# Re-timing the boundary between the input phase and the output projection: spill schedule, block order of the first output slots, engine choice for query and weight moves

A Trainium2 kernel in Tile, reviewed for correctness before it was run.

## The reference

~~~python
import math
import jax, jax.numpy as jnp
from jax import lax
import numpy as np
D_MODEL = 2048
BATCH = 1
SEQ = 1024
DEPTH = 1
N_MIXERS = 3
HEAD_DIM = 64
N_HEADS = D_MODEL // HEAD_DIM
BRANCH = N_HEADS * HEAD_DIM
N_KV_A = N_HEADS // 8
KV_A = N_KV_A * HEAD_DIM
WINDOW = 128
BLOCK = 128
NORM_EPS = 1e-6
NEG = -1e30
A_COLS = BRANCH + 2 * KV_A + BRANCH
B_COLS = 4 * BRANCH
C_COLS = 4 * BRANCH + N_HEADS
kernel_name = "hybrid_swa_stickbreak_fox_trunk"
def _n_layers_of(kind):
    return sum(1 for i in range(DEPTH) if i % N_MIXERS == kind)
def _alibi_slopes(n):
    return jnp.asarray(2.0 ** (-8.0 * np.arange(1, n + 1, dtype=np.float32) / n), dtype=jnp.float32)
def rmsnorm(x, g):
    xf = x.astype(jnp.float32)
    r = lax.rsqrt(jnp.mean(xf * xf, axis=-1, keepdims=True) + NORM_EPS)
    return (xf * r * g.astype(jnp.float32)).astype(x.dtype)
def swa_sink_mixer(h, w_in, sinks):
    B, S, _ = h.shape
    nb = S // BLOCK
    G = N_HEADS // N_KV_A
    q, k, v, z = jnp.split(h @ w_in, [BRANCH, BRANCH + KV_A, BRANCH + 2 * KV_A], axis=-1)
    q = q.reshape(B, nb, BLOCK, N_KV_A, G, HEAD_DIM).astype(jnp.float32)
    k = k.reshape(B, nb, BLOCK, N_KV_A, HEAD_DIM).astype(jnp.float32)
    v = v.reshape(B, nb, BLOCK, N_KV_A, HEAD_DIM).astype(jnp.float32)
    def band(a):
        prev = jnp.concatenate([jnp.zeros_like(a[:, :1]), a[:, :-1]], axis=1)
        return jnp.concatenate([prev, a], axis=2)
    kb, vb = band(k), band(v)
    scores = jnp.einsum('bnqhgd,bnkhd->bnhgqk', q, kb) * (HEAD_DIM ** -0.5)
    qi = jnp.arange(BLOCK)[:, None]
    kj = jnp.arange(2 * BLOCK)[None, :]
    dist = (qi + BLOCK - kj).astype(jnp.float32)
    s_pos = jnp.arange(nb)[:, None, None] * BLOCK - BLOCK + kj[None]
    valid = (dist >= 0) & (dist < WINDOW) & (s_pos >= 0)
    slopes = _alibi_slopes(N_HEADS).reshape(N_KV_A, G)
    scores = scores - slopes[:, :, None, None] * dist
    scores = jnp.where(valid[None, :, None, None], scores, NEG)
    sink = sinks.astype(jnp.float32).reshape(N_KV_A, G)
    sink_col = jnp.broadcast_to(sink[None, None, :, :, None, None], scores.shape[:-1] + (1,))
    p = jax.nn.softmax(jnp.concatenate([scores, sink_col], axis=-1), axis=-1)[..., :-1]
    o = jnp.einsum('bnhgqk,bnkhd->bnqhgd', p, vb).reshape(B, S, BRANCH)
    return o, z
def stick_breaking_mixer(h, w_in):
    B, S, _ = h.shape
    nb = S // BLOCK
    q, k, v, z = jnp.split(h @ w_in, 4, axis=-1)
    q = q.reshape(B, nb, BLOCK, N_HEADS, HEAD_DIM).transpose(1, 0, 3, 2, 4).astype(jnp.float32)
    k = k.reshape(B, S, N_HEADS, HEAD_DIM).astype(jnp.float32)
    v = v.reshape(B, S, N_HEADS, HEAD_DIM).astype(jnp.float32)
    s_pos = jnp.arange(S)
    scale = HEAD_DIM ** -0.5
    def block(args):
        qb, n = args
        t_pos = n * BLOCK + jnp.arange(BLOCK)
        logits = jnp.einsum('bhqd,bshd->bhqs', qb, k) * scale
        before = s_pos[None, :] < t_pos[:, None]
        log_fail = jnp.where(before, jax.nn.log_sigmoid(-logits), 0.0)
        incl = lax.cumsum(log_fail, axis=3, reverse=True)
        suffix = jnp.concatenate([incl[..., 1:], jnp.zeros_like(incl[..., :1])], axis=-1)
        a = jnp.where(before, jnp.exp(jax.nn.log_sigmoid(logits) + suffix), 0.0)
        return jnp.einsum('bhqs,bshd->bqhd', a, v)
    o = lax.map(block, (q, jnp.arange(nb)))
    o = o.transpose(1, 0, 2, 3, 4).reshape(B, S, BRANCH)
    return o, z
def forgetting_mixer(h, w_in, b_f):
    B, S, _ = h.shape
    nb = S // BLOCK
    q, k, v, z, f_logit = jnp.split(h @ w_in, [BRANCH, 2 * BRANCH, 3 * BRANCH, 4 * BRANCH], axis=-1)
    log_f = jax.nn.log_sigmoid(f_logit.astype(jnp.float32) + b_f.astype(jnp.float32))
    cum = lax.cumsum(log_f, axis=1).transpose(0, 2, 1)
    q = q.reshape(B, nb, BLOCK, N_HEADS, HEAD_DIM).transpose(1, 0, 3, 2, 4).astype(jnp.float32)
    cq = cum.reshape(B, N_HEADS, nb, BLOCK).transpose(2, 0, 1, 3)
    k = k.reshape(B, S, N_HEADS, HEAD_DIM).astype(jnp.float32)
    v = v.reshape(B, S, N_HEADS, HEAD_DIM).astype(jnp.float32)
    s_pos = jnp.arange(S)
    scale = HEAD_DIM ** -0.5
    def block(args):
        qb, cqb, n = args
        t_pos = n * BLOCK + jnp.arange(BLOCK)
        logits = jnp.einsum('bhqd,bshd->bhqs', qb, k) * scale + cqb[..., :, None] - cum[:, :, None, :]
        causal = s_pos[None, :] <= t_pos[:, None]
        p = jax.nn.softmax(jnp.where(causal, logits, NEG), axis=-1)
        return jnp.einsum('bhqs,bshd->bqhd', p, v)
    o = lax.map(block, (q, cq, jnp.arange(nb)))
    o = o.transpose(1, 0, 2, 3, 4).reshape(B, S, BRANCH)
    return o, z
def setup_inputs(seed: int = 0) -> dict:
    key = jax.random.key(seed)
    ks = jax.random.split(key, 12)
    n_a, n_b, n_c = _n_layers_of(0), _n_layers_of(1), _n_layers_of(2)
    f32 = jnp.float32
    nrm = jax.random.normal
    return {
        "x": nrm(ks[0], (BATCH, SEQ, D_MODEL), f32),
        "g_pre": 1.0 + 0.02 * nrm(ks[1], (DEPTH, D_MODEL), f32),
        "g_post": 1.0 + 0.02 * nrm(ks[2], (DEPTH, D_MODEL), f32),
        "w_in_a": nrm(ks[3], (n_a, D_MODEL, A_COLS), f32) * D_MODEL ** -0.5,
        "w_out_a": nrm(ks[4], (n_a, BRANCH, D_MODEL), f32) * BRANCH ** -0.5,
        "sinks_a": 0.5 * nrm(ks[5], (n_a, N_HEADS), f32),
        "w_in_b": nrm(ks[6], (n_b, D_MODEL, B_COLS), f32) * D_MODEL ** -0.5,
        "w_out_b": nrm(ks[7], (n_b, BRANCH, D_MODEL), f32) * BRANCH ** -0.5,
        "w_in_c": nrm(ks[8], (n_c, D_MODEL, C_COLS), f32) * D_MODEL ** -0.5,
        "b_f_c": 1.0 + 5.0 * jax.random.uniform(ks[9], (n_c, N_HEADS), f32),
        "w_out_c": nrm(ks[10], (n_c, BRANCH, D_MODEL), f32) * BRANCH ** -0.5,
    }
def reference(x, g_pre, g_post, w_in_a, w_out_a, sinks_a, w_in_b, w_out_b, w_in_c, b_f_c, w_out_c):
    for i in range(DEPTH):
        kind, j = i % N_MIXERS, i // N_MIXERS
        h = rmsnorm(x, g_pre[i])
        if kind == 0:
            o, z = swa_sink_mixer(h, w_in_a[j], sinks_a[j])
            w_out = w_out_a[j]
        elif kind == 1:
            o, z = stick_breaking_mixer(h, w_in_b[j])
            w_out = w_out_b[j]
        else:
            o, z = forgetting_mixer(h, w_in_c[j], b_f_c[j])
            w_out = w_out_c[j]
        y = (o.astype(z.dtype) * jax.nn.silu(z)) @ w_out
        x = x + rmsnorm(y, g_post[i])
    return x
_drawn_inputs = setup_inputs
def setup_inputs(seed=0):
    import zlib
    import numpy as np
    out = dict(_drawn_inputs(seed))
    spreads = {}
    factors = {}
    for name, (base, spread) in spreads.items():
        noise = np.random.default_rng([zlib.crc32(name.encode()), seed]).standard_normal(out[name].shape)
        drawn = base * np.exp(spread * noise) if base else spread * noise
        out[name] = __import__('jax').numpy.asarray(drawn.astype(out[name].dtype))
    for name, factor in factors.items():
        out[name] = (out[name] * factor).astype(out[name].dtype)
    return out
~~~

## The kernel before

This version passed the check below.

~~~python
from contextlib import ExitStack
import numpy as np
import concourse.bass as bass
import concourse.tile as tile
from concourse import mybir
from concourse.masks import make_identity
from concourse._compat import with_exitstack
F32 = mybir.dt.float32
F32R = mybir.dt.float32r
BF16 = mybir.dt.bfloat16
I32 = mybir.dt.int32
U32 = mybir.dt.uint32
AF = mybir.ActivationFunctionType
ALU = mybir.AluOpType
AX = mybir.AxisListType
P = 128
D = 2048
SEQ = 1024
HALF = 512
NB = HALF // P
KC = D // P
NH = 32
HD = 64
NKV = 4
NPAIR = NH // 2
COL_K = D
COL_V = D + NKV * HD
COL_Z = D + 2 * NKV * HD
EPS = 1e-6
BIG = 1e30
QUAD = 4
NQUAD = NH // QUAD
QTR = P // QUAD
WIN = P + QTR
SLOPES = [float(s) for s in 2.0 ** (-8.0 * np.arange(1, QUAD + 1, dtype=np.float32) / NH)]
RAW_BUFS = 4
SPLIT_BUFS = 3
G_BUFS = 4
LOOK_SPLIT = 2
LOOK_W = 3
LO_BUFS = 6
LOOK_DMA = 5
WARM = 8
F_BUFS = 1
SQ_SLOT, FIN_SLOT, FIN_STEP = 12, 10, 7
W_BUFS = 3
PD_BUFS = 4
S_BUFS, O_BUFS = 3, 1
SPILL = 13
OUT_SLOT = 128 + SPILL
QSL, ZSL = ((4, 7), (8, 9)), (11, 15)
SSL, TSL, FSL, VSL = 8, 12, 16, (18, 15)
MOVES = "AADPAADPAADAAADP"
PRE_PARTS = (122, 124, 126)
PIN_FROM = 125
TSL_LAST, VSL_LAST = 14, ((18, 18, 18, 16), (18, 17, 16, 16))
@with_exitstack
def tile_swa_layer(
    ctx: ExitStack,
    tc: tile.TileContext,
    x: bass.AP,
    g_pre: bass.AP,
    g_post: bass.AP,
    w_in: bass.AP,
    w_out: bass.AP,
    sinks: bass.AP,
    out: bass.AP,
):
    nc = tc.nc
    xf = x.rearrange("b s d -> (b s) d")
    of = out.rearrange("b s d -> (b s) d")
    w1 = w_in.rearrange("o k c -> (o k) c")
    w2 = w_out.rearrange("o k c -> (o k) c")
    const = ctx.enter_context(tc.tile_pool(name="const", bufs=1))
    kvp = ctx.enter_context(tc.tile_pool(name="kvp", bufs=1))
    hp = ctx.enter_context(tc.tile_pool(name="hp", bufs=1))
    up = ctx.enter_context(tc.tile_pool(name="up", bufs=1))
    gp = ctx.enter_context(tc.tile_pool(name="gp", bufs=RAW_BUFS))
    sm = ctx.enter_context(tc.tile_pool(name="sm", bufs=4))
    dram = ctx.enter_context(tc.tile_pool(name="dram", bufs=1, space=bass.MemoryType.DRAM))
    ps = ctx.enter_context(tc.tile_pool(name="ps", bufs=2, space=bass.MemoryType.PSUM))
    ident = const.tile([P, P], F32, name="ident")
    make_identity(nc, ident)
    qrows = [slice(QTR * a, QTR * (a + 1)) for a in range(QUAD)]
    setup = tc.tile_pool(name="setup", bufs=1)
    stp = setup.__enter__()
    maskf = stp.tile([P, QTR], F32, name="maskf")
    nc.gpsimd.memset(maskf, 1.0)
    disti = stp.tile([P, P], I32, name="disti")
    for rows in qrows:
        nc.gpsimd.affine_select(
            out=maskf[rows], in_=maskf[rows], pattern=[[1, QTR]], compare_op=ALU.is_gt, fill=0.0, base=0,
            channel_multiplier=-1,
        )
        nc.gpsimd.iota(disti[rows], pattern=[[-1, P]], base=P - QTR, channel_multiplier=1)
    mask = const.tile([P, QTR], U32, name="mask")
    nc.vector.tensor_copy(mask, maskf)
    distb = const.tile([P, P], F32, name="distb")
    nc.vector.tensor_copy(distb, disti)
    nc.vector.scalar_tensor_tensor(
        distb[:, P - QTR :], maskf, float(P), distb[:, P - QTR :], op0=ALU.mult, op1=ALU.add
    )
    for a, rows in enumerate(qrows):
        nc.vector.tensor_scalar(distb[rows], distb[rows], SLOPES[a], None, op0=ALU.mult)
    setup.__exit__(None, None, None)
    big = const.tile([P, 1], F32, name="big")
    nc.vector.memset(big, BIG)
    mhalf = const.tile([P, 1], F32, name="mhalf")
    nc.vector.memset(mhalf, -0.5)
    sinks_all = const.tile([P, NQUAD, QUAD], F32, name="sinks_all")
    nsink = const.tile([P, NQUAD], F32, name="nsink")
    ssp = const.tile([P, 2, NB, 4], F32, name="ssp")
    r2 = const.tile([P, 2, NB], F32, name="r2")
    ssx = const.tile([P, NB, 4], F32, name="ssx")
    rcol = const.tile([P, NB], F32, name="rcol")
    rhalf = const.tile([P, NB], F32, name="rhalf")
    rrow = const.tile([P, HALF], F32, name="rrow")
    ssx1 = const.tile([P, NB, 4], F32, name="ssx1")
    rcol1 = const.tile([P, NB], F32, name="rcol1")
    gcol = const.tile([P, KC], F32, name="gcol")
    k_x = kvp.tile([P, NKV, 2, 5, P], F32R, tag="k", name="k_x")
    v_n = kvp.tile([P, 5, NKV, P], F32R, tag="vn", name="v_n")
    v_s = kvp.tile([P, NB, NKV, P], F32R, tag="vs", name="v_s")
    nc.gpsimd.memset(v_n[:, 0, :, :].bitcast(F32), 0.0)
    nc.gpsimd.memset(k_x[:, :, :, 0, :].bitcast(F32), 0.0)
    y_dram = dram.tile([HALF, D], F32, name="y_dram")
    def rsqrt(dst, ss, rest=EPS):
        n = dst.shape[1]
        v = sm.tile([P, n], F32, tag="rs_v", name="rs_v")
        nc.vector.tensor_scalar(v, ss, 1.0 / D, rest, op0=ALU.mult, op1=ALU.add)
        r0 = sm.tile([P, n], F32, tag="rs_r", name="rs_r")
        nc.gpsimd.tensor_tensor(r0, v, mhalf.broadcast_to([P, n]) if n > 1 else mhalf, op=ALU.pow)
        w = sm.tile([P, n], F32, tag="rs_w", name="rs_w")
        nc.vector.scalar_tensor_tensor(w, r0, -0.5, r0, op0=ALU.mult, op1=ALU.mult)
        nc.vector.tensor_tensor(w, w, v, op=ALU.mult)
        nc.vector.scalar_tensor_tensor(dst, w, 1.5, r0, op0=ALU.add, op1=ALU.mult)
    def src_in(col, g):
        return w1[g * 512 : (g + 1) * 512, col : col + P].rearrange("(k p) c -> p k c", p=P)
    def src_v(g):
        return w1[g * 256 : (g + 1) * 256, COL_V : COL_V + 256].rearrange("(k p) c -> p k c", p=P)
    def src_out(c, k):
        return w2[k * P : (k + 1) * P, c * 512 : (c + 1) * 512]
    stream = []
    for half in range(2):
        for g in range(8):
            stream.append((src_v(g), 2, "v", ("v", g)))
        for t in range(2):
            for g in range(4):
                stream.append((src_in(COL_K + t * P, g), 4, "k", ("k", t, g)))
        for p in range(0, NPAIR, 2):
            for col in (p * P, (p + 1) * P, COL_Z + p * P, COL_Z + (p + 1) * P):
                for g in range(4):
                    stream.append((src_in(col, g), 4, "in", ("in", col, g)))
        for c in range(3 if half else 4):
            for k in range(KC):
                stream.append((src_out(c, k), 1, "out", ("out", c, k)))
                if half and c and k % 2:
                    kl = 8 * (c - 1) + k // 2
                    stream.append((src_out(3, kl), 1, kl, ("out", 3, kl)))
    state = {"dma": 0, "split": 0, "use": 0, "part": 0, "take": 0, "pin": False}
    raws, splits = {}, {}
    wl = []
    kept = {}
    def lo_tile():
        return gp.tile([P, 512], F32R, tag="g_lo", name="g_lo", bufs=LO_BUFS)
    def pump_dma(limit):
        while state["dma"] < min(limit, len(stream)):
            i = state["dma"]
            src, nk, kind, key = stream[i]
            raw = gp.tile([P, 512], F32, tag="raw", name="raw")
            nc.sync.dma_start(raw.rearrange("p (k c) -> p k c", k=nk) if nk > 1 else raw, src)
            lo = None
            if key in kept:
                lo = wl[1][:, kind, :] if isinstance(kind, int) else lo_tile()
                nc.sync.dma_start(lo.bitcast(F32), kept[key])
            raws[i] = (raw, lo)
            state["dma"] += 1
    def pump_split(limit):
        while state["split"] < min(limit, len(stream)):
            i = state["split"]
            pump_dma(i + 1)
            raw, lo = raws.pop(i)
            kind, key = stream[i][2:]
            if isinstance(kind, int):
                hi = wl[0][:, kind, :]
            else:
                hi = gp.tile([P, 512], F32R, tag="g_hi", name="g_hi", bufs=G_BUFS)
            nc.scalar.copy(hi, raw)
            if lo is None:
                lo = lo_tile()
                nc.vector.tensor_tensor(lo, raw, hi.bitcast(F32), op=ALU.subtract)
                kept[key] = dram.tile([P, 512], F32, name=f"lo{i}")
                nc.sync.dma_start(kept[key], lo.bitcast(F32))
            splits[i] = (hi, lo)
            state["split"] += 1
    def next_granule(look_split=LOOK_W, look_dma=LOOK_DMA):
        while isinstance(stream[state["use"]][2], int):
            state["use"] += 1
        i = state["use"]
        state["use"] += 1
        pump_split(i + 1 + look_split)
        pump_dma(i + 1 + look_dma)
        return splits.pop(i)
    def x_src(half, c0, c1):
        return xf[half * HALF : (half + 1) * HALF, c0:c1].rearrange("(b p) c -> p b c", p=P)
    def x_transpose(xs, k, h):
        pt = ps.tile([P, NB, P], F32, tag="o" if k % 4 == 3 else "s", name="pt_x", bufs=O_BUFS if k % 4 == 3 else S_BUFS)
        for b in range(NB):
            nc.tensor.transpose(pt[:, b, :], xs[:, b, :], ident)
        pt = pt.rearrange("p b t -> p (b t)")
        nc.scalar.activation(h[0][:, k, :], pt, AF.Copy, scale=gcol[:, k : k + 1])
        nc.vector.scalar_tensor_tensor(
            h[1][:, k, :], pt, gcol[:, k : k + 1], h[0][:, k, :].bitcast(F32), op0=ALU.mult, op1=ALU.subtract
        )
    def x_square(xs, c, junks, pin):
        for b in range(NB):
            acc = ssx[:, b, c : c + 1]
            if b < 2:
                pin(nc.scalar.activation(junks[0], xs[:, b, :], AF.Square, accum_out=acc))
            else:
                pin(
                    nc.vector.tensor_tensor_reduce(
                        out=junks[1], in0=xs[:, b, :], in1=xs[:, b, :], scale=1.0, scalar=0.0,
                        op0=ALU.mult, op1=ALU.add, accum_out=acc,
                    )
                )
    def x_scales(ss, r):
        ms = sm.tile([P, NB], F32, tag="ms", name="ms")
        nc.vector.tensor_reduce(ms, ss, axis=AX.X, op=ALU.add)
        rsqrt(r, ms)
    def x_row(r, dst):
        pt = ps.tile([P, NB, P], F32, tag="o", name="pt_r", bufs=O_BUFS)
        for b in range(NB):
            nc.tensor.transpose(pt[:, b, :], r[:, b : b + 1].broadcast_to([P, P]), ident)
        nc.scalar.copy(dst, pt.rearrange("p b t -> p (b t)"))
    def broadcast_row(dst, row):
        nc.sync.dma_start(dst, row.broadcast_to([P, dst.shape[1]]))
    def v_evac(pv, b, half):
        src = pv.rearrange("p (k d) -> p k d", d=HD)
        r = 0.5 if half else rhalf[:, b : b + 1]
        vh = v_n[:, b + 1, :, 0:HD]
        nc.scalar.activation(vh, src, AF.Copy, scale=r)
        nc.vector.scalar_tensor_tensor(
            v_n[:, b + 1, :, HD:P], src, r, vh.bitcast(F32), op0=ALU.mult, op1=ALU.subtract
        )
        nc.gpsimd.tensor_copy(v_s[0:HD, b], v_n[HD:P, b].bitcast(F32))
        nc.gpsimd.tensor_copy(v_s[HD:P, b], v_n[0:HD, b + 1].bitcast(F32))
    def v_diff(pool, kv):
        y = pool.tile([P, 2, NB, P], F32R, tag="vy", name="v_y", bufs=1)
        d = pool.tile([P, NB, P], F32, tag="vd", name="v_d", bufs=1)
        nc.gpsimd.tensor_tensor(
            d, v_n[:, 0:NB, kv, :].bitcast(F32), v_n[:, 1 : NB + 1, kv, :].bitcast(F32), op=ALU.subtract
        )
        nc.gpsimd.tensor_tensor(d[:, :, 0:HD], d[:, :, 0:HD], d[:, :, HD:P], op=ALU.add)
        for i, rows in enumerate((slice(0, HD), slice(HD, P))):
            src = d[rows, :, 0:HD]
            yh, yl = y[rows, i, :, 0:HD], y[rows, i, :, HD:P]
            nc.gpsimd.tensor_copy(yh, src)
            nc.gpsimd.tensor_tensor(yl, src, yh.bitcast(F32), op=ALU.subtract)
            other = slice(HD, P) if i == 0 else slice(0, HD)
            nc.gpsimd.tensor_copy(y[other, i], y[rows, i].bitcast(F32))
        return y
    def k_evac(pk, t, half):
        k32 = pk
        if not half:
            k32 = gp.tile([P, 512], F32, tag="tmp", name="k32", bufs=1)
            nc.vector.tensor_tensor(k32, pk, rrow, op=ALU.mult)
        pk3 = k32.rearrange("p (b j) -> p b j", j=P)
        for i in range(2):
            kv = 2 * t + i
            src = pk3[i * HD : (i + 1) * HD]
            here, there = slice(i * HD, (i + 1) * HD), slice((1 - i) * HD, (2 - i) * HD)
            kh, kl = k_x[here, kv, 0, 1:5, :], k_x[here, kv, 1, 1:5, :]
            nc.scalar.copy(kh, src)
            nc.vector.tensor_copy(k_x[there, kv, 0, 1:5, :], kh.bitcast(F32))
            nc.vector.tensor_tensor(kl, src, kh.bitcast(F32), op=ALU.subtract)
            nc.vector.tensor_copy(k_x[there, kv, 1, 1:5, :], kl.bitcast(F32))
    def passes(gr, h):
        return ((gr[0], h[0]), (gr[1], h[0]), (gr[0], h[1]))
    def mm(*args, **kw):
        ins = nc.tensor.matmul(*args, **kw)
        if state["pin"]:
            tc.keep_in_program_order(ins)
    def in_slot(acc, h, g, fresh, done):
        gr = next_granule()
        for i in range(4):
            k = g * 4 + i
            for j, (w, hh) in enumerate(passes(gr, h)):
                mm(
                    acc,
                    lhsT=w[:, i * P : (i + 1) * P],
                    rhs=hh[:, k, :],
                    start=fresh and i == 0 and j == 0,
                    stop=done and i == 3 and j == 2,
                )
    def att_scores(a, half, b, s, e):
        i = a["quad"]
        kv = i // 2
        s_ps = ps.tile([P, 512], F32, tag="s", name="s_ps", bufs=S_BUFS)
        s3 = s_ps[:, 0 : 2 * WIN].rearrange("p (l c) -> p l c", c=WIN)
        if s == 0 and e == 0:
            a["t", b] = a["pool"].tile([P, 2, 2, P + 1], F32, tag="t", name="t", bufs=2)
            a["m", b] = sm.tile([P, 2, 2], F32, tag="m", name="m")
            a["den", b] = sm.tile([P, 2, 2], F32, tag="den", name="den")
            nc.gpsimd.tensor_copy(
                a["t", b][:, :, :, P : P + 1], nsink[:, i : i + 1].unsqueeze(2).unsqueeze(3).broadcast_to([P, 2, 2, 1])
            )
        t, m, den = a["t", b][:, s, e], a["m", b][:, s, e : e + 1], a["den", b][:, s, e : e + 1]
        q0 = (2 * s + e) * QTR
        mm(
            s3,
            lhsT=a["q", b // 2][:, 4 * (b % 2) + 2 * s + e, :, :].rearrange("p a i -> p (a i)"),
            rhs=k_x[:, kv].rearrange("p l b j -> p l (b j)")[:, :, b * P + q0 : b * P + q0 + WIN],
            start=True,
            stop=True,
        )
        if half == 0 and b == 0:
            if P - q0 > QTR:
                nc.vector.memset(s3[:, 0, QTR : P - q0], BIG)
            nc.vector.copy_predicated(s3[:, 0, P:], mask, big.broadcast_to([P, QTR]))
        else:
            nc.vector.copy_predicated(s3[:, :, P:], mask.unsqueeze(1).broadcast_to([P, 2, QTR]), s3[:, :, 0:QTR])
        nc.vector.scalar_tensor_tensor(t[:, 0:P], distb, 2.0 ** -i, s3[:, 1, QTR:], op0=ALU.mult, op1=ALU.add)
        nc.vector.tensor_tensor_reduce(
            out=t[:, 0:P],
            in0=s3[:, 0, QTR:],
            in1=t[:, 0:P],
            scale=1.0,
            scalar=nsink[:, i : i + 1],
            op0=ALU.add,
            op1=ALU.min,
            accum_out=m,
        )
        nc.scalar.activation(t, t, AF.Exp, bias=m, scale=-1.0, accum_out=den)
    def att_transpose(a, half, b, fast):
        pool = a["pool"]
        t, den = a.pop(("t", b)), a.pop(("den", b))
        rec = sm.tile([P, 2, 2], F32, tag="rec", name="rec")
        nc.vector.reciprocal(rec, den)
        wb = 2 if half else W_BUFS
        w = pool.tile([P, QUAD, 2, 2, QTR], F32, tag="w", name="w", bufs=wb)
        for e, dst, src, n in ((0, 0, QTR, 3), (0, 3, 0, 1), (1, 0, 0, 4)):
            if half:
                nc.vector.tensor_tensor(
                    w[:, dst : dst + n, :, e, :].rearrange("p g s i -> p s g i"),
                    t[:, :, e, src : src + n * QTR].rearrange("p s (g i) -> p s g i", i=QTR),
                    rec[:, :, e : e + 1].unsqueeze(3).broadcast_to([P, 2, n, QTR]),
                    op=ALU.mult,
                )
                continue
            for s in range(2):
                nc.scalar.activation(
                    w[:, dst : dst + n, s, e, :],
                    t[:, s, e, src : src + n * QTR].rearrange("p (g i) -> p g i", i=QTR),
                    AF.Copy, scale=rec[:, s, e : e + 1],
                )
        wt = pool.tile([P, QUAD, P], F32, tag="w", name="wt", bufs=wb)
        nc.vector.transpose(wt.rearrange("p g c -> p (g c)"), w.rearrange("p g s e i -> p (g s e i)"))
        x = pool.tile([P, QUAD, P], F32, tag="w", name="px", bufs=wb)
        if fast:
            for n in range(QUAD * QUAD):
                k, c = divmod(n, QUAD)
                copy = {"A": nc.scalar.copy, "P": nc.gpsimd.tensor_copy, "D": nc.vector.tensor_copy}[MOVES[n]]
                copy(x[qrows[3 - k], c, :], wt[qrows[c], 3 - k, :])
        else:
            pd = dram.tile([P, QUAD * P], F32, tag="pd", name="pd", bufs=PD_BUFS)
            nc.sync.dma_start(pd, wt.rearrange("p g c -> p (g c)"))
            src = pd.rearrange("(c i) (k j) -> k i c j", i=QTR, j=P)
            for k in range(QUAD):
                nc.sync.dma_start(x[qrows[k]], src[k])
        a["x", b] = x
        if fast:
            att_parts(a, half, b, lambda ins: ins)
    def att_parts(a, half, b, pin):
        pool = a["pool"]
        x = a.pop(("x", b))
        f = pool.tile([P, 2, QUAD, P], F32R, tag="f", name="f", bufs=F_BUFS)
        g = pool.tile([P, QUAD, P], F32R, tag="g", name="g", bufs=1)
        pin(nc.scalar.copy(f[:, 0], x))
        pin(nc.vector.tensor_tensor(f[:, 1], x, f[:, 0].bitcast(F32), op=ALU.subtract))
        first = half == 0 and b == 0
        for l, dst in () if first else ((0, slice(HD, P)), (1, slice(0, HD))):
            nc.gpsimd.affine_select(
                out=g[dst].rearrange("p a (s i) -> p (a s) i", i=HD),
                in_=f[HD:P, l].rearrange("p a (s i) -> p (a s) i", i=HD).bitcast(F32),
                pattern=[[0, 2 * QUAD], [-1, HD]], compare_op=ALU.is_gt, fill=0.0, base=0, channel_multiplier=1,
            )
        a["f", b] = (f, g)
    def att_values(a, half, b):
        i = a["quad"]
        kv = i // 2
        pool = a["pool"]
        f, g = a.pop(("f", b))
        y = a["y"]
        o_ps = ps.tile([P, 4, 2, HD], F32, tag="o", name="o_ps", bufs=O_BUFS)
        flat = o_ps.rearrange("p a h i -> p (a h i)")
        for s in range(2):
            v = v_n[:, b + 1, kv, :] if s else v_s[:, b, kv, :]
            cols = slice(s * HD, (s + 1) * HD)
            terms = ((v, f[:, 0, :, cols]), (v, f[:, 1, :, cols]), (y[:, s, b, :], g[:, :, cols]))
            if half == 0 and b == 0:
                terms = terms[:2]
            for j, (lhsT, rhs) in enumerate(terms):
                ins = nc.tensor.matmul(
                    flat[:, s * 256 : (s + 1) * 256].rearrange("p (a i) -> p a i", i=HD), lhsT=lhsT, rhs=rhs,
                    start=s == 0 and j == 0, stop=j + 1 == len(terms), skip_group_check=True,
                )
                if s or j or state["pin"]:
                    tc.keep_in_program_order(ins)
        oc = pool.tile([P, 4, HD], F32, tag="oc", name="oc", bufs=1)
        s = pool.tile([P, 2, 2, HD], F32, tag="sb", name="s_o", bufs=1)
        s4 = s.rearrange("p s e i -> p (s e) i")
        nc.scalar.copy(oc[0:HD], o_ps[HD:P, :, 0, :])
        nc.scalar.copy(oc[HD:P], o_ps[0:HD, :, 1, :])
        nc.vector.tensor_tensor(s4[0:HD], o_ps[0:HD, :, 0, :], oc[0:HD], op=ALU.add)
        nc.vector.tensor_tensor(s4[HD:P], o_ps[HD:P, :, 1, :], oc[HD:P], op=ALU.add)
        sl = slice(b * P, (b + 1) * P)
        for e in range(2):
            nc.vector.tensor_tensor(
                a["u"][:, 2 * i + e, sl].rearrange("p (s i) -> p s i", i=HD),
                s[:, :, e, :],
                a["z", e][:, sl].rearrange("p (s i) -> p s i", i=HD),
                op=ALU.mult,
            )
    events = {}
    def at(slot, fn):
        events.setdefault(slot, []).append(fn)
    def run_events(slot):
        for fn in events.pop(slot, []):
            fn()
    def q_evac(a, half, e, acc, part):
        if e == 0:
            a["q", part] = a["pool"].tile([P, 2 * NB, QUAD, QTR], F32R, tag=f"q{part}", name="q", bufs=1)
        n = HALF // 2
        cols = slice(part * n, (part + 1) * n)
        scale = 1.0
        if half:
            src, scale = acc[:, cols], -0.125
        else:
            src = gp.tile([P, HALF], F32, tag="tmp", name="q32", bufs=1)[:, 0:n]
            nc.vector.scalar_tensor_tensor(src, acc[:, cols], -0.125, rrow[:, cols], op0=ALU.mult, op1=ALU.mult)
        src = src.rearrange("p (t i) -> p t i", i=QTR)
        low, high = slice(0, HD), slice(HD, P)
        for hh, here, there in ((0, low, high), (1, high, low)):
            qh = a["q", part][here, :, 2 * e + hh, :]
            lo = a["q", part][there, :, 2 * e + hh, :]
            if half:
                nc.scalar.mul(qh, src[here], scale)
                nc.vector.scalar_tensor_tensor(
                    lo, src[here], scale, qh.bitcast(F32), op0=ALU.mult, op1=ALU.subtract
                )
            else:
                nc.scalar.copy(qh, src[here])
                nc.vector.tensor_tensor(lo, src[here], qh.bitcast(F32), op=ALU.subtract)
    def z_evac(a, half, e, acc):
        z = a["pool"].tile([P, HALF], F32, tag="z", name="z", bufs=3)
        th = gp.tile([P, HALF], F32, tag="tmp", name="th", bufs=1)
        src = acc
        if not half:
            nc.vector.tensor_tensor(z, acc, rrow, op=ALU.mult)
            src = z
        nc.scalar.activation(th, src, AF.Tanh, scale=0.5)
        nc.vector.scalar_tensor_tensor(z, th, 1.0, src, op0=ALU.add, op1=ALU.mult)
        a["z", e] = z
    def in_phase(half, h, u, pool):
        for n, slot in enumerate(PRE_PARTS):
            at(slot, lambda n=n: pump_parts(state["take"] + n + 1))
        y = None
        for i in range(NQUAD):
            s0 = 16 * i
            a = {"pool": pool, "quad": i, "u": u}
            accs = []
            if i % 2 == 0:
                y = {}
                at(s0 + VSL[half] - 3, lambda y=y, kv=i // 2: y.update(t=v_diff(pool, kv)))
            for part, slots in enumerate(QSL):
                for e, slot in enumerate(slots):
                    at(s0 + slot, lambda a=a, e=e, part=part, accs=accs: q_evac(a, half, e, accs[e], part))
            for e, slot in enumerate(ZSL):
                at(s0 + slot, lambda a=a, e=e, accs=accs: z_evac(a, half, e, accs[2 + e]))
            last = i == NQUAD - 1
            for b in range(NB):
                sb = s0 + 4 * b
                for s in range(2):
                    for e in range(2):
                        at(sb + SSL + 2 * s + e, lambda a=a, b=b, s=s, e=e: att_scores(a, half, b, s, e))
                at(sb + (TSL_LAST if last else TSL), lambda a=a, b=b, last=last: att_transpose(a, half, b, half or last))
                if not (half or last):
                    at(sb + FSL, lambda a=a, b=b: att_parts(a, half, b, tc.keep_in_program_order))
                at(
                    sb + (VSL_LAST[half][b] if last else VSL[half]),
                    lambda a=a, b=b, y=y: (a.update(y=y["t"]), att_values(a, half, b)),
                )
            for j in range(4):
                accs.append(ps.tile([P, HALF], F32, tag="acc", name="acc_i", bufs=4))
                for g in range(4):
                    state["pin"] = s0 + 4 * j + g >= PIN_FROM
                    in_slot(accs[j], h, g, g == 0, g == 3)
                    run_events(s0 + 4 * j + g)
    parts, pieces = [], {}
    def pump_parts(limit):
        while state["part"] < min(limit, len(parts)):
            i = state["part"]
            src, cols = parts[i]()
            hi = gp.tile([P, 512], F32R, tag="u_hi", name="u_hi", bufs=SPLIT_BUFS)
            lo = gp.tile([P, 512], F32R, tag="u_lo", name="u_lo", bufs=SPLIT_BUFS)
            hi_v, lo_v = (x.rearrange("p (k t) -> p k t", t=cols) if cols < 512 else x for x in (hi, lo))
            nc.scalar.copy(hi_v, src)
            nc.vector.tensor_tensor(lo_v, src, hi_v.bitcast(F32), op=ALU.subtract)
            pieces[i] = (hi, lo)
            state["part"] += 1
    def next_part():
        i = state["take"]
        state["take"] += 1
        pump_parts(i + 1 + LOOK_SPLIT)
        return pieces.pop(i)
    def out_slot(accs, k, fresh, done):
        gr = next_granule()
        u = next_part()
        for b in range(NB):
            for j, (w, uu) in enumerate(passes(gr, u)):
                mm(
                    accs[b],
                    lhsT=uu[:, b * P : (b + 1) * P],
                    rhs=w,
                    start=fresh and j == 0,
                    stop=done and j == 2,
                )
    def y_evac(acc, half, b, c, yg, gpost, junk):
        nc.scalar.activation(junk, acc, AF.Square, accum_out=ssp[:, half, b, c : c + 1])
        nc.vector.tensor_tensor(yg, acc, gpost, op=ALU.mult)
    def y_scale(half, b):
        ss = sm.tile([P, 1], F32, tag="ss", name="ss")
        nc.vector.tensor_reduce(ss, ssp[:, half, b, :], axis=AX.X, op=ALU.add)
        rsqrt(r2[:, half, b : b + 1], ss)
    def finalize(pool, b, c):
        rows, cols = slice(b * P, (b + 1) * P), slice(c * 512, (c + 1) * 512)
        yt = pool.tile([P, 512], F32, tag="xt1", name="fin_y", bufs=2)
        xt = pool.tile([P, 512], F32, tag="xt1", name="fin_x", bufs=2)
        nc.sync.dma_start(yt, y_dram[rows, cols])
        nc.sync.dma_start(xt, xf[rows, cols])
        def finish():
            tc.keep_in_program_order(
                nc.vector.scalar_tensor_tensor(yt, yt, r2[:, 0, b : b + 1], xt, op0=ALU.mult, op1=ALU.add)
            )
            nc.sync.dma_start(of[rows, cols], yt)
        return finish
    def v_accs():
        return [ps.tile([P, 2, 256], F32, tag="acc", name="acc_v", bufs=4) for _ in range(2)]
    def v_slot(pvs, h, k, gr):
        i = k % 2
        for b in range(NB):
            for j, (w, hh) in enumerate(passes(gr, h)):
                mm = nc.tensor.matmul(
                    pvs[b // 2][:, b % 2, :],
                    lhsT=hh[:, k, b * P : (b + 1) * P],
                    rhs=w[:, i * 256 : (i + 1) * 256],
                    start=k == 0 and j == 0 and b % 2 == 0,
                    stop=k == KC - 1 and j == 2,
                    skip_group_check=True,
                )
                if k == 0 and b % 2:
                    tc.keep_in_program_order(mm)
    h_hi = hp.tile([P, KC, HALF], F32R, tag="hh", name="h_hi0")
    h_lo = hp.tile([P, KC, HALF], F32R, tag="hl", name="h_lo0")
    h0 = (h_hi, h_lo)
    xall = up.tile([P, NB, D], F32, tag="u", name="xall")
    def x_cols(k0, k1):
        nc.sync.dma_start(xall[:, :, k0 * P : k1 * P], x_src(0, k0 * P, k1 * P))
    with tc.tile_pool(name="pro", bufs=1) as pro:
        junks = [pro.tile([P, 512], BF16, name=f"junk{i}") for i in range(2)]
        grow = gp.tile([P, 512], F32, tag="tmp", name="grow", bufs=1)[0:KC, 0:P]
        gps = ps.tile([P, KC], F32, tag="s", name="gps", bufs=S_BUFS)
        x_cols(0, 1)
        nc.sync.dma_start(grow, g_pre.rearrange("o (k p) -> (o k) p", p=P))
        pump_dma(1)
        x_cols(1, 2)
        warm = ps.tile([P, NB, P], F32, tag="o", name="warm", bufs=O_BUFS)
        for i in range(WARM):
            nc.tensor.transpose(warm[:, i % NB, :], ident, ident)
        nc.tensor.transpose(gps, grow, ident[:KC, :KC])
        nc.vector.tensor_copy(gcol, gps)
        x_cols(2, 4)
        pump_dma(2)
        x_cols(4, 6)
        pump_split(1)
        pump_dma(3)
        pvs = v_accs()
        def x_piece(k):
            x_transpose(xall[:, :, k * P : (k + 1) * P], k, h0)
        x_piece(0)
        x_piece(1)
        x_cols(6, 8)
        nc.sync.dma_start(sinks_all.rearrange("p q a -> p (q a)"), sinks.broadcast_to([P, NH]))
        for a, rows in enumerate(qrows):
            nc.gpsimd.tensor_scalar(nsink[rows], sinks_all[rows, :, a], -1.0, None, op0=ALU.mult)
        for k in range(KC):
            if k % 2 == 0:
                gr = next_granule(1, 3)
                if k + 8 < KC:
                    x_cols(k + 8, k + 10)
            v_slot(pvs, h0, k, gr)
            if k + 2 < KC:
                x_piece(k + 2)
            if k == KC - 3:
                for c in range(3):
                    x_square(xall[:, :, c * 512 : (c + 1) * 512], c, junks, tc.keep_in_program_order)
            if k == KC - 1:
                x_square(xall[:, :, 3 * 512 :], 3, junks, tc.keep_in_program_order)
        x_scales(ssx, rcol)
        nc.vector.tensor_scalar(rhalf, rcol, 0.5, None, op0=ALU.mult)
        for b in range(NB):
            v_evac(pvs[b // 2][:, b % 2, :], b, 0)
    def k_phase(h, half):
        for t in range(2):
            acc = ps.tile([P, HALF], F32, tag="acc", name="acc_k", bufs=4)
            for g in range(4):
                in_slot(acc, h, g, g == 0, g == 3)
                if t == 0 and g == 0 and not half:
                    x_row(rcol, rrow)
            k_evac(acc, t, half)
    k_phase(h0, 0)
    def new_u(n):
        u = up.tile([P, KC, HALF], F32, tag="u", name=f"u{n}")
        return u
    def out_accs(c):
        if c % 2 == 0:
            return [ps.tile([P, 512], F32, tag="acc", name="acc_o", bufs=4) for _ in range(NB)]
        tags = (("s", S_BUFS),) * S_BUFS + (("o", O_BUFS),) * O_BUFS
        return [ps.tile([P, 512], F32, tag=t, name="acc_s", bufs=n) for t, n in tags]
    u0 = new_u(0)
    parts += [lambda k=k: (u0[:, k, :], 512) for c in range(4) for k in range(KC)]
    rrow1 = const.tile([P, HALF], F32, name="rrow1")
    with tc.tile_pool(name="att0", bufs=1) as att:
        def sq_load(b, c):
            xp = gp.tile([P, 512], F32, tag="raw", name="xp")
            nc.sync.dma_start(xp, xf[HALF + b * P : HALF + (b + 1) * P, c * 512 : (c + 1) * 512])
            at(SQ_SLOT + 6 * (4 * b + c) + 4, lambda: sq_make(xp, b, c))
        def sq_make(xp, b, c):
            xjunk = att.tile([P, 512], BF16, tag="oc", name="xjunk", bufs=1)
            tc.keep_in_program_order(nc.scalar.activation(xjunk, xp, AF.Square, accum_out=ssx1[:, b, c : c + 1]))
        for b in range(NB):
            for c in range(4):
                at(SQ_SLOT + 6 * (4 * b + c), lambda b=b, c=c: sq_load(b, c))
        at(SQ_SLOT + 6 * 16 + 4, lambda: x_scales(ssx1, rcol1))
        in_phase(0, h0, u0, att)
        accs = out_accs(0)
        for k in range(SPILL):
            run_events(128 + k)
            out_slot(accs, k, k == 0, False)
        state["pin"] = False
    h1 = (
        hp.tile([P, KC, HALF], F32R, tag="hh", name="h_hi1"),
        hp.tile([P, KC, HALF], F32R, tag="hl", name="h_lo1"),
    )
    with tc.tile_pool(name="out0", bufs=1) as op:
        junks = [op.tile([P, 512], BF16, name=f"junk1{i}") for i in range(2)]
        xts = {}
        x_row(rcol1, rrow1)
        def chunk_load(k):
            xb = op.tile([P, HALF], F32, tag="xb", name="xb", bufs=4)
            for a in range(4):
                d0 = k * P + 32 * a
                nc.sync.dma_start(
                    xb[32 * a : 32 * a + 32, :].rearrange("j (c i) -> j c i", i=32),
                    xf[HALF:SEQ, d0 : d0 + 32].rearrange("(c j) i -> j c i", j=32),
                )
            xts["b", k] = xb
        def chunk_split(k):
            xt = op.tile([P, HALF], F32, tag="xtr", name="xtr", bufs=2)
            tc.keep_in_program_order(nc.vector.transpose(xt, xts.pop(("b", k))))
            nc.vector.tensor_tensor(xt, xt, rrow1, op=ALU.mult)
            nc.scalar.activation(h1[0][:, k, :], xt, AF.Copy, scale=gcol[:, k : k + 1])
            nc.vector.scalar_tensor_tensor(
                h1[1][:, k, :], xt, gcol[:, k : k + 1], h1[0][:, k, :].bitcast(F32), op0=ALU.mult, op1=ALU.subtract
            )
        for k in range(KC):
            at(OUT_SLOT + max(3 * k - 3, 0), lambda k=k: chunk_load(k))
            at(OUT_SLOT + 3 + 3 * k, lambda k=k: chunk_split(k))
        for c in range(4):
            if c:
                accs = out_accs(c)
            gpo = op.tile([P, 512], F32, tag="gpo", name="gpo", bufs=1)
            broadcast_row(gpo, g_post[:, c * 512 : (c + 1) * 512])
            for k in range(SPILL if c == 0 else 0, KC):
                out_slot(accs, k, k == 0, k == KC - 1)
                run_events(128 + 16 * c + k)
            for b in range(NB):
                yg = op.tile([P, 512], F32, tag="yg", name="yg", bufs=2)
                y_evac(accs[b], 0, b, c, yg, gpo, junks[0])
                nc.sync.dma_start(y_dram[b * P : (b + 1) * P, c * 512 : (c + 1) * 512], yg)
    assert not events, sorted(events)
    pvs = v_accs()
    for k in range(KC):
        if k % 2 == 0:
            gr = next_granule()
        v_slot(pvs, h1, k, gr)
        if k == 3:
            nc.gpsimd.tensor_copy(k_x[:, :, :, 0, :], k_x[:, :, :, 4, :].bitcast(F32))
            nc.gpsimd.tensor_copy(v_n[:, 0], v_n[:, 4].bitcast(F32))
    for b in range(NB):
        v_evac(pvs[b // 2][:, b % 2, :], b, 1)
    k_phase(h1, 1)
    u1 = new_u(1)
    parts += [lambda k=k: (u1[:, k, :], 512) for c in range(3) for k in range(KC)]
    parts += [lambda b=b, j=j: (u1[:, 4 * j : 4 * j + 4, b * P : (b + 1) * P], P) for b in range(NB) for j in range(4)]
    with tc.tile_pool(name="att1", bufs=1) as att:
        fins = {}
        def fin_start(b, c):
            fins[(b, c)] = finalize(att, b, c)
        for b in range(NB):
            at(2 * b, lambda b=b: y_scale(0, b))
            for c in range(4):
                s0 = FIN_SLOT + FIN_STEP * (4 * b + c)
                at(s0, lambda b=b, c=c: fin_start(b, c))
                at(s0 + 4, lambda b=b, c=c: fins.pop((b, c))())
        in_phase(1, h1, u1, att)
        accs = out_accs(0)
        for k in range(SPILL):
            run_events(128 + k)
            out_slot(accs, k, k == 0, False)
        state["pin"] = False
    assert not events, sorted(events)
    y01 = kvp.tile([P, 2, D], F32, tag="k", name="y01")
    yts = [y01[:, 0], y01[:, 1]] + [kvp.tile([P, D], F32, tag=t, name="y23") for t in ("vn", "vs")]
    wl += (
        hp.tile([P, KC, 512], F32R, tag="hh", name="wl_hi"),
        hp.tile([P, KC, 512], F32R, tag="hl", name="wl_lo"),
    )
    with tc.tile_pool(name="out1", bufs=1) as op:
        junk = op.tile([P, 512], BF16, name="junk2")
        for c in range(3):
            if c:
                accs = out_accs(c)
            gpo = op.tile([P, 512], F32, tag="gpo", name="gpo1", bufs=2)
            broadcast_row(gpo, g_post[:, c * 512 : (c + 1) * 512])
            for k in range(SPILL if c == 0 else 0, KC):
                out_slot(accs, k, k == 0, k == KC - 1)
                run_events(128 + 16 * c + k)
            for b in range(NB):
                y_evac(accs[b], 1, b, c, yts[b][:, c * 512 : (c + 1) * 512], gpo, junk)
        pump_split(len(stream))
        assert not events, sorted(events)
        gpo = op.tile([P, 512], F32, tag="gpo", name="gpo1", bufs=2)
        broadcast_row(gpo, g_post[:, 3 * 512 : 4 * 512])
        part = op.tile([P, NB], F32, name="part")
        nc.vector.tensor_reduce(part, ssp[:, 1, :, 0:3], axis=AX.X, op=ALU.add)
        nc.vector.tensor_scalar(part, part, 1.0 / D, EPS, op0=ALU.mult, op1=ALU.add)
        for b in range(NB):
            blk = NB + b
            acc = ps.tile([P, 512], F32, tag="acc", name="acc_l", bufs=4)
            xt = []
            for c in range(4):
                xt.append(op.tile([P, 512], F32, tag="xt1", name="xt1", bufs=4))
                nc.sync.dma_start(xt[c], xf[blk * P : (blk + 1) * P, c * 512 : (c + 1) * 512])
            for k in range(KC):
                i = k % 4
                if i == 0:
                    u = next_part()
                for j, (w, uu) in enumerate(passes(wl, u)):
                    nc.tensor.matmul(
                        acc,
                        lhsT=uu[:, i * P : (i + 1) * P],
                        rhs=w[:, k, :],
                        start=k == 0 and j == 0,
                        stop=k == KC - 1 and j == 2,
                    )
            nc.scalar.activation(junk, acc, AF.Square, accum_out=ssp[:, 1, b, 3:4])
            rsqrt(r2[:, 1, b : b + 1], ssp[:, 1, b, 3:4], part[:, b : b + 1])
            nc.vector.tensor_tensor(yts[b][:, 3 * 512 :], acc, gpo, op=ALU.mult)
            for c in range(4):
                sl = slice(c * 512, (c + 1) * 512)
                nc.vector.scalar_tensor_tensor(
                    yts[b][:, sl], yts[b][:, sl], r2[:, 1, b : b + 1], xt[c],
                    op0=ALU.mult, op1=ALU.add,
                )
                nc.sync.dma_start(of[blk * P : (blk + 1) * P, sl], yts[b][:, sl])
_INS = ["x", "g_pre", "g_post", "w_in_a", "w_out_a", "sinks_a"]
def kernel(**inputs):
    import concourse.bacc as bacc
    from concourse.bass_utils import run_bass_kernel_spmd
    nc = bacc.Bacc("TRN2", target_bir_lowering=False, num_devices=1, dynamic_dma_scratch_size=1024)
    arrays, args = {}, []
    for name in _INS:
        a = np.ascontiguousarray(inputs[name])
        arrays[f"in_{name}"] = a
        args.append(nc.dram_tensor(f"in_{name}", a.shape, mybir.dt.from_np(a.dtype), kind="ExternalInput").ap())
    args.append(nc.dram_tensor("out_0", (1, SEQ, D), F32, kind="ExternalOutput").ap())
    with tile.TileContext(nc, schedule_with_timeline_sim=True) as tc:
        tile_swa_layer(tc, *args)
    r = run_bass_kernel_spmd(nc, [arrays], core_ids=[0])
    return r.results[0]["out_0"]
~~~

## The change

The change smooths the passage from attention into the output projection. The first two output slots now run token blocks 0 to 2 first and block 3 afterwards, so the tensor engine need not wait for the last gate accumulator to be evacuated. One more output slot is spilled into the attention scope, and the last value step of the first half moves one slot later to give its inputs more time. The residual of the first half's queries and some of the block moves go to GpSimd, to relieve the vector and scalar engines.

~~~diff
--- before.py
+++ after.py
@@ -45,16 +45,16 @@
 SQ_SLOT, FIN_SLOT, FIN_STEP = 12, 10, 7
 W_BUFS = 3
 PD_BUFS = 4
 S_BUFS, O_BUFS = 3, 1
-SPILL = 13
+SPILL = 14
 OUT_SLOT = 128 + SPILL
 QSL, ZSL = ((4, 7), (8, 9)), (11, 15)
 SSL, TSL, FSL, VSL = 8, 12, 16, (18, 15)
-MOVES = "AADPAADPAADAAADP"
+MOVES = "AADPAADPAPDAPADP"
 PRE_PARTS = (122, 124, 126)
 PIN_FROM = 125
-TSL_LAST, VSL_LAST = 14, ((18, 18, 18, 16), (18, 17, 16, 16))
+TSL_LAST, VSL_LAST = 14, ((18, 18, 18, 17), (18, 17, 16, 16))
 @with_exitstack
 def tile_swa_layer(
     ctx: ExitStack,
     tc: tile.TileContext,
@@ -450,9 +450,9 @@
                     lo, src[here], scale, qh.bitcast(F32), op0=ALU.mult, op1=ALU.subtract
                 )
             else:
                 nc.scalar.copy(qh, src[here])
-                nc.vector.tensor_tensor(lo, src[here], qh.bitcast(F32), op=ALU.subtract)
+                nc.gpsimd.tensor_tensor(lo, src[here], qh.bitcast(F32), op=ALU.subtract)
     def z_evac(a, half, e, acc):
         z = a["pool"].tile([P, HALF], F32, tag="z", name="z", bufs=3)
         th = gp.tile([P, HALF], F32, tag="tmp", name="th", bufs=1)
         src = acc
@@ -508,25 +508,37 @@
             nc.scalar.copy(hi_v, src)
             nc.vector.tensor_tensor(lo_v, src, hi_v.bitcast(F32), op=ALU.subtract)
             pieces[i] = (hi, lo)
             state["part"] += 1
-    def next_part():
+    def next_part(look=LOOK_SPLIT):
         i = state["take"]
         state["take"] += 1
-        pump_parts(i + 1 + LOOK_SPLIT)
+        pump_parts(i + 1 + look)
         return pieces.pop(i)
-    def out_slot(accs, k, fresh, done):
-        gr = next_granule()
-        u = next_part()
-        for b in range(NB):
+    def out_mms(accs, blocks, gr, u, fresh, done):
+        for b in blocks:
             for j, (w, uu) in enumerate(passes(gr, u)):
                 mm(
                     accs[b],
                     lhsT=uu[:, b * P : (b + 1) * P],
                     rhs=w,
                     start=fresh and j == 0,
                     stop=done and j == 2,
                 )
+    def out_slot(accs, k, fresh, done):
+        out_mms(accs, range(NB), next_granule(), next_part(), fresh, done)
+    def spill(accs):
+        run_events(128)
+        first = next_granule(LOOK_W - 1), next_part(1)
+        out_mms(accs, range(3), *first, True, False)
+        run_events(129)
+        second = next_granule(LOOK_W - 1), next_part(1)
+        out_mms(accs, range(3), *second, False, False)
+        out_mms(accs, (3,), *first, True, False)
+        out_mms(accs, (3,), *second, False, False)
+        for k in range(2, SPILL):
+            run_events(128 + k)
+            out_slot(accs, k, False, False)
     def y_evac(acc, half, b, c, yg, gpost, junk):
         nc.scalar.activation(junk, acc, AF.Square, accum_out=ssp[:, half, b, c : c + 1])
         nc.vector.tensor_tensor(yg, acc, gpost, op=ALU.mult)
     def y_scale(half, b):
@@ -644,11 +656,9 @@
                 at(SQ_SLOT + 6 * (4 * b + c), lambda b=b, c=c: sq_load(b, c))
         at(SQ_SLOT + 6 * 16 + 4, lambda: x_scales(ssx1, rcol1))
         in_phase(0, h0, u0, att)
         accs = out_accs(0)
-        for k in range(SPILL):
-            run_events(128 + k)
-            out_slot(accs, k, k == 0, False)
+        spill(accs)
         state["pin"] = False
     h1 = (
         hp.tile([P, KC, HALF], F32R, tag="hh", name="h_hi1"),
         hp.tile([P, KC, HALF], F32R, tag="hl", name="h_lo1"),
@@ -714,20 +724,18 @@
                 s0 = FIN_SLOT + FIN_STEP * (4 * b + c)
                 at(s0, lambda b=b, c=c: fin_start(b, c))
                 at(s0 + 4, lambda b=b, c=c: fins.pop((b, c))())
         in_phase(1, h1, u1, att)
+        wl += (
+            hp.tile([P, KC, 512], F32R, tag="hh", name="wl_hi"),
+            hp.tile([P, KC, 512], F32R, tag="hl", name="wl_lo"),
+        )
         accs = out_accs(0)
-        for k in range(SPILL):
-            run_events(128 + k)
-            out_slot(accs, k, k == 0, False)
+        spill(accs)
         state["pin"] = False
     assert not events, sorted(events)
     y01 = kvp.tile([P, 2, D], F32, tag="k", name="y01")
     yts = [y01[:, 0], y01[:, 1]] + [kvp.tile([P, D], F32, tag=t, name="y23") for t in ("vn", "vs")]
-    wl += (
-        hp.tile([P, KC, 512], F32R, tag="hh", name="wl_hi"),
-        hp.tile([P, KC, 512], F32R, tag="hl", name="wl_lo"),
-    )
     with tc.tile_pool(name="out1", bufs=1) as op:
         junk = op.tile([P, 512], BF16, name="junk2")
         for c in range(3):
             if c:
~~~

## The check

The check is the build for the chip, then a run in the instruction-level simulator with its race detector on. The run must end, and the outputs must be finite and agree with the reference within bounds. The ways it can end:

A. it passes
B. a data race: two accesses to the same memory (SBUF, PSUM or DRAM) that nothing orders, a PSUM bank conflict among them
C. a semaphore race: a wait that different increments can meet, or an increment or clear that is not ordered with a wait and can change what the wait sees
D. deadlock or hang: instructions wait on each other for ever, whether the build finds the cycle, the simulator stops, or the run times out
E. NaN or inf turns up in an output or on the way
F. wrong values: finite, but they differ from the reference by more than the check allows
G. a read of memory that was never written or still holds another tile's data, or an access out of bounds
H. the build refuses the kernel: no space, an operand or instruction that the hardware rules do not allow, or a check of the builder such as low-precision accumulation
I. the chip stops the program with an error

## The review, before the run

**Event slots.** `SPILL = 14` makes `spill` run events 128 to 141. For the last quad, `s0 = 112`.
- Values in half 0 now fall at 130, 134, 138 and 124+17 = 141. In half 1 they fall at 130, 133, 136 and 140. Every event is run.
- `chunk_split(15)` lands at 142+3+45 = 190, below the last slot, 191. The `assert not events` lines hold.
- With one `f` buffer, values of block b are still issued before the transpose of b+1 in the shared slots 130, 134 and 138.

**Producer of `u0` against the lookahead of `pump_parts` (least trusted).** `att_values` writes `a["u"][:, 2 * i + e, sl]`. Quad 7 therefore fills `u0[:, 14]` and `u0[:, 15]`, one 128-column block per call. Parts are read as `u0[:, k, :]`, all 512 columns.
- In `spill`, `next_part()` for k calls `pump_parts(k + 1 + 2)`. At k = 12 the limit is 15, and parts 0 to 13 are already done, so it emits part 14: `nc.scalar.copy(hi_v, src)` on `u0[:, 14, :]`.
- That happens in slot 140. Before the change, block 3's values ran in `run_events(140)`, just ahead of this read. Now they run in slot 141, at k = 13.
- The copy and the following subtract therefore come first in program order. Tile takes the later `u` write as a write after a read, so it will not hold the copy back for it.
- Columns 384:512 of `u0[:, 14]` have not been written by `u0`. `u0` shares tag `"u"` with `xall` in a one-buffer pool. Flat elements 7552 to 7679 are `xall` block 3, columns 1408 to 1535, which were loaded earlier. The simulator refuses such a read. Without that guard, block 3's first output chunk would be wrong.
- Half 1 is safe: its block 3 stays at 140, ahead of the same pump.

**Split pieces.** `PRE_PARTS` makes three pieces, and `next_part(1)` asks for limits 2 and 3, so nothing new is allocated while piece 0 waits for block 3. At k = 2 pieces 3 and 4 reuse the slots of 0 and 1, whose last matmuls are already issued. Safe.

**Weight granules.** The reduced split lookahead keeps `hi` tiles at four, equal to `G_BUFS`. In half 1 the second call's `pump_dma` starts `lo` of granule 6, which waits for granule 0. Granule 0 is released by block 3's matmuls, which do not depend on granule 6. It is a delay and not a cycle.

**`wl` moved earlier.** At k = 13 in half 1 the DMA lookahead reaches the first integer-kind granule, which needs `wl[1]`. The tiles are now created before `spill`. Their slots wait for the readers of `h1`, all issued by the end of `in_phase`. Safe.

**PSUM accumulators.** `out_accs(0)` uses four `acc` tiles. First writes remain in order 0, 1, 2, 3. Block 3 gets `start` on `first` and plain accumulation on `second`. `stop` still comes at k = 15. Safe.

**GpSimd subtract.** This is the half-0 branch, where `src` is the SBUF tile `q32`. The GPSIMD reference page's rule that this engine cannot access PSUM is therefore kept. The output goes to the other 64 partitions, as GpSimd copies in `v_evac` already do. Tile orders it against `q32` reuse. Small legality risk.

**`MOVES`.** It still has 16 letters, and all moved tiles are in SBUF. Numerics are otherwise unchanged.

Chances: A 6%, B 1%, C 1%, D 3%, E 2%, F 5%, G 79%, H 2%, I 1%.
Forecast: G

## The result

The version read memory that it had not written, or went out of bounds.

~~~text
RuntimeError: Attempt to read data for sbuf tensor u0_794 (id: 98) accessed memory that's potentially conflicting with
  - xall_130 (line 579, id: 29)
~~~

## The repair

A later version passed the same check. Against the failing version:

~~~diff
--- before.py
+++ after.py
@@ -524,8 +524,8 @@
                     start=fresh and j == 0,
                     stop=done and j == 2,
                 )
-    def out_slot(accs, k, fresh, done):
-        out_mms(accs, range(NB), next_granule(), next_part(), fresh, done)
+    def out_slot(accs, k, fresh, done, look=LOOK_SPLIT):
+        out_mms(accs, range(NB), next_granule(), next_part(look), fresh, done)
     def spill(accs):
         run_events(128)
         first = next_granule(LOOK_W - 1), next_part(1)
@@ -537,7 +537,7 @@
         out_mms(accs, (3,), *second, False, False)
         for k in range(2, SPILL):
             run_events(128 + k)
-            out_slot(accs, k, False, False)
+            out_slot(accs, k, False, False, min(LOOK_SPLIT, 13 - k) if k < SPILL - 1 else LOOK_SPLIT)
     def y_evac(acc, half, b, c, yg, gpost, junk):
         nc.scalar.activation(junk, acc, AF.Square, accum_out=ssp[:, half, b, c : c + 1])
         nc.vector.tensor_tensor(yg, acc, gpost, op=ALU.mult)
~~~

## Which parts matter

Each of these was run through the same check:

- only the part of the repair at lines 527 to 528 (from `def out_slot(accs, k, fresh, done):`) of the failing version: read memory that it had not written, or went out of bounds, as before

## Why

**The producer moved one slot.** The change sets `VSL_LAST` for half 0, block 3 from 16 to 17. For the last quad `s0 = 16 * 7 = 112` and for block 3 `sb = 112 + 12 = 124`, so `att_values` moves from slot 140 to slot 141. It writes `a["u"][:, 2 * i + e, sl]`. With i = 7 these are chunks 14 and 15 of `u0`, and with b = 3 they are columns 384:512.

**The reader did not move.** In `spill`, from k = 2 on, slot k runs `run_events(128 + k)` and then `out_slot`, whose `next_part()` calls `pump_parts(i + 1 + look)` with `look` equal to `LOOK_SPLIT`, which is 2.
- At k = 11 the limit is 14, so parts 0 to 13 exist.
- At k = 12 the limit is 15. Part 14 is made just after `run_events(140)`: `nc.scalar.copy(hi_v, src)` and the subtract read all 512 columns of `u0[:, 14, :]`.
- Block 3's values are issued only at k = 13, by `run_events(141)`.

Before the change both fell in slot 140, and events run before the slot's parts. The margin was zero slots, and the delay made it minus one.

**The message.** `u0` is allocated by `new_u` with tag "u" in a pool of one buffer, which `xall` held before. Columns 384:512 of chunk 14 are flat elements 7552 to 7679. That is block 3, columns 1408 to 1535, of `xall`. No `u0` write has covered them at the read, so they still count as `xall`'s bytes. The message names exactly this pair, `u0_794` read against `xall_130`. Tile keeps the order in which the code states a read and a later write, so it could not repair the order itself.

**The repair.** The call in `spill` now passes `min(LOOK_SPLIT, 13 - k) if k < SPILL - 1 else LOOK_SPLIT`. For k = 2 to 11 this is still 2. At k = 12 it is 1, so the limit is 14 and part 14 is not made. At k = 13 it is 2 again. The limit becomes 16 and parts 14 and 15 are made after `run_events(141)` has issued the values. In effect one number in one slot of each half changes.

This is a cure. The write now stands ahead of the read in program order, and Tile orders the two. In half 1 block 3 stays at slot 140, so the smaller look at k = 12 there only delays a piece.

The other repair lines, the `look` parameter of `out_slot` and `next_part(look)`, only carry the number. Alone they leave the default of 2, and the run of that part failed as before. The call line alone was not run. It passes a fifth argument that the old `out_slot` does not take, so the two parts belong together.

The rest of the change stays in the passing version: the three-then-one block order, the GpSimd subtract, the new `MOVES`, the earlier `wl` and `SPILL = 14`. None of it makes the check fail once the look is shortened. Setting the half-0 entry back to 16 should also remove the fault (not run).

**Not settled.** The message gives neither chunk nor instruction. That the split of part 14 raised it follows from counting. The copy is the likely one, because the subtract reads the `hi_v` that the copy writes and so runs after it.

## On a chip

Yes, by the code: the split would read old `xall` values in columns 384:512 of chunk 14, so the first output chunk of those 128 tokens would be wrong, and through the row's sum of squares their whole normalised rows. The values would be finite and nothing would report them. This rests on the kernel's code alone; no chip run is shown.

## The review in hindsight

The forecast was right, and the review named the cause. The deciding step was putting the lookahead limit beside the new slot number: "At k = 12 the limit is 15, and parts 0 to 13 are already done, so it emits part 14", set against "Now they run in slot 141, at k = 13". That gave the reader, the missing writer and the half.

The flat-index count, `xall` block 3, columns 1408 to 1535, then predicted which older tensor the tool would name. The review also cleared half 1 for the right reason, since its block 3 stays at 140.

It also listed what would follow without the simulator's guard, wrong values in the first output chunk, and chose G, having stated that the simulator refuses such a read. The places it cleared, such as the GpSimd subtract, the new `MOVES` and the earlier `wl`, all stand in the version that passes.

## What to carry to other kernels

When a change delays a producer by a slot, compute for each consumer the slot in which its lookahead issues the read, not the slot in which the piece is used. Tile orders accesses as the code states them, so a read issued before its producer becomes a read of old bytes and not a wait. In a pool with one buffer per tag those bytes belong to the tag's previous tile, where there was one and it wrote them. Check the last group of a pipelined loop separately, because its offsets often differ and its margin may already be zero.
